# A change to a kernel

A Trainium2 kernel in raw Bass. Each change is traced through the code before it is run; then its result is given, and at the end why.

## The inputs

From the reference program:

~~~python
D_MODEL = 1024
BATCH = 1
SEQ = 512
DEPTH = 2
DEC_BATCH = 8
DEC_SEQ = 4
PAST_LEN = 4096
PAGE_SIZE = 128
N_MIXERS = 2
N_LRU = (DEPTH + 1) // 2
N_GDN = DEPTH // 2
CONV_W = 4
LRU_WIDTH = D_MODEL
LRU_BLOCKS = 4
LRU_BW = LRU_WIDTH // LRU_BLOCKS
LRU_C = 8.0
GDN_HEADS = 8
GDN_DK = 128
GDN_DV = 128
GDN_QK = GDN_HEADS * GDN_DK
GDN_VW = GDN_HEADS * GDN_DV
GDN_CONV_DIM = 2 * GDN_QK + GDN_VW
GDN_IN_DIM = GDN_CONV_DIM + GDN_VW + 2 * GDN_HEADS
GDN_CHUNK = 64
MEM_LEN = 256
XA_HEADS = 4
XA_HD = D_MODEL // XA_HEADS
D_FF = 3 * D_MODEL
N_EXPERTS = 8
TOP_K = 2
D_FF_EXPERT = D_FF // 2
DN_ALPHA = (2 * DEPTH) ** 0.25
DN_BETA = (8 * DEPTH) ** -0.25
LN_EPS = 1e-5
RMS_EPS = 1e-6
kernel_name = "hybrid_rglru_gdn_memxattn_decode_step"
~~~

The reference program's inputs, by name, type and shape:

~~~text
x_prompt: float32 [1, 512, 1024]
x_sample: float32 [8, 4, 1024]
mem_prompt: float32 [1, 256, 1024]
state_lru_h: float32 [1, 8, 1024]
state_lru_conv: float32 [1, 8, 3, 1024]
state_gdn_s: float32 [1, 8, 8, 128, 128]
state_gdn_conv: float32 [1, 8, 3, 3072]
cache_mem_k: float32 [2, 8, 256, 4, 256]
cache_mem_v: float32 [2, 8, 256, 4, 256]
ln_g: float32 [2, 3, 1024]
ln_b: float32 [2, 3, 1024]
xa_wq: float32 [2, 1024, 1024]
xa_wk: float32 [2, 1024, 1024]
xa_wv: float32 [2, 1024, 1024]
xa_wo: float32 [2, 1024, 1024]
lru_w_in: float32 [1, 1024, 2048]
lru_conv_w: float32 [1, 4, 1024]
lru_conv_b: float32 [1, 1024]
lru_gate_w: float32 [1, 4, 256, 512]
lru_gate_b: float32 [1, 4, 512]
lru_lambda: float32 [1, 1024]
lru_w_out: float32 [1, 1024, 1024]
gdn_w_in: float32 [1, 1024, 4112]
gdn_conv_w: float32 [1, 4, 3072]
gdn_a_log: float32 [1, 8]
gdn_dt_bias: float32 [1, 8]
gdn_norm_g: float32 [1, 128]
gdn_w_out: float32 [1, 1024, 1024]
ffn_w_gu: float32 [1, 1024, 6144]
ffn_w_down: float32 [1, 3072, 1024]
moe_router: float32 [1, 1024, 8]
moe_w_gu: float32 [1, 8, 1024, 3072]
moe_w_down: float32 [1, 8, 1536, 1024]
~~~

## The kernel

This version passes the check below. Parts that the changes do not touch are left out, as marked.

~~~python
import concourse.bass as bass
from concourse import mybir
from contextlib import ExitStack
P = 128
D, KT = 1024, 8
TP, NB, TS = 512, 8, 4
NS = NB * TS
T = TP + NS
HT = T // 2
CW, HIST = 4, 3
EXTP = HIST + TP
SEG = HIST + TS
# ... lines 13 to 16 left out
GH, C, NC = 8, 128, 4
NT = NC + 1
NE, FF, FT = 8, 1536, 12
HALVES = 2
# ... lines 21 to 28 stand in the diff
WIDE = 4
SPLITS = 4
TBANK = (5, 6, 7, 0, 1, 2, 3, 5, 6, 7)
EARLY = 3
BLK = 4
ALPHA = float((2 * NL) ** 0.25)
LRU_C = 8.0
RAW, SPLIT, PIECES = 4, 2, 4
RING, PAIRS = 3, NB
# ... lines 38 to 43 stand in the diff
    _in[_r % 2] += _n
    _out += _n
    IN_BY.append(_in[_r % 2])
    OUT_BY.append(_out)
_COLS = [("lcw", 8 * 4), ("lcb", 8), ("lgb", 16), ("lam", 8), ("h0", 64), ("lhist", 192),
         ("lng", 48), ("lnb", 48), ("gcw", 96), ("ng", 1), ("router", 64), ("wba", 128),
# ... lines 50 to 55 left out
_TABS = [("ident", 128), ("ones", 128), ("mincl", 128), ("levels", LEVELS * 128), ("smincl", 32), ("smask", NB)]
# ... lines 57 to 80 left out
    start, before = chain.base + chain.k, chain.total
# ... lines 82 to 95 left out
def trunk(nc, I, O):
    F, R = mybir.dt.float32, mybir.dt.float32r
    ALU, ACT, AX = mybir.AluOpType, mybir.ActivationFunctionType, mybir.AxisListType
    MUL, ADD, SUB = ALU.mult, ALU.add, ALU.subtract
    ds = bass.ds
    with ExitStack() as ctx:
# ... lines 102 to 108 left out
        flat = lambda v: v.rearrange("p a b -> p (a b)")
# ... lines 110 to 122 left out
        lnsq = sb("lnsq", [P, 2, T])
        lnr = sb("lnr", [P, T])
        ps = ctx.enter_context(nc.psum_tensor("ps", [P, 8, 512], F))
# ... lines 126 to 130 left out
        rows_y = nc.dram_tensor("rows_y", (ROWS, D), F, kind="Internal").ap()
# ... lines 132 to 146 left out
        def pc(name, a=0, b=None):
            lo, hi = PO[name]
            return par[:, lo + a:(hi if b is None else lo + b)]
# ... lines 150 to 152 left out
        ident, ones = tc("ident"), tc("ones")
# ... lines 154 to 163 left out
        ld_x, ld_par, ld_tab = sem("ld_x"), sem("ld_par"), sem("ld_tab")
# ... lines 165 to 187 left out
        r_pe, r_act, r_dve = sem("r_pe"), sem("r_act"), sem("r_dve")
# ... lines 189 to 195 left out
        m_sent, m_in, m_x, m_xe = sem("m_sent"), [sem("m_in0"), sem("m_in1")], sem("m_x"), sem("m_xe")
# ... lines 197 to 199 left out
        m_sum, SUM = lru_dve, 6 * BLK
# ... lines 201 to 204 left out
        m_silu, m_h, m_yt, m_tr, m_ye, m_out = (sem("m_silu"), sem("m_h"), sem("m_yt"), sem("m_tr"),
                                                sem("m_ye"), sem("m_out"))
        c_in_y, c_stat, c_rstd, c_norm, c_tr, c_ev = ([sem(f"c_in_y{t}") for t in range(NT)], sem("c_stat"),
                                                      sem("c_rstd"), sem("c_norm"), sem("c_tr"), sem("c_ev"))
# ... lines 209 to 277 left out
        A_p, A_pt = tk(4, MEM), tk(MT, TP)
        A_own = tk(KT, NB * NS)
        A_diag = A_own.rearrange("p g (b c) -> p g b c", b=NB)
        A_st = flat(A_pt).rearrange("p (a b) -> p a b", b=MEM)
# ... lines 282 to 284 left out
        own = bass.AP(A_own.tensor, A_own.offset, [A_own.ap[0], [NB * NS, KT], [NS + TS, NB], [1, TS]])
        crossed = ps[:, 3, 0:2 * P].rearrange("p (a h t) -> p h a t", a=2, h=XH)
        high, low = (v[:, :, TP:T].rearrange("p (h a) t -> p h a t", a=2) for v in (xh, xl))
# ... lines 288 to 290 left out
        R_i = tk(NT, 8).bitcast(mybir.dt.uint32)
        R_f, R_w, R_g, R_o, R_row = tk(NT, 8), tk(NT, 2), tk(NT, NE), tk(NT, NE), tk(T)
        R_over = tk(1).bitcast(mybir.dt.int32)
        R_sel, R_cum, R_sl, R_tmp = tk(NT + 1, 8), tk(NT + 1, 8), tk(NT, 8), tk(NT, 8)
# ... lines 295 to 298 left out
        R_at = tk(2, NT)
        R_slot = tk(2, NT).bitcast(mybir.dt.uint32)
        M_tri = tk(P)
        C_st, C_mv, C_rs, C_nb = tk(NT, 12), tk(NT, 2), tk(NT, 1), tk(NT, 1)
        M_half, M_sum, M_hf = tk(2, CMAX), tk(2, CMAX), tk(2, CMAX)
        tk(-(M_hf.offset - work[:, :].offset) % 8)
        M_x1 = tk(2 * KT * CMAX)
        M_hs = tk(2 * FT * CMAX)
# ... lines 307 to 312 stand in the diff
                return (moe_x0, moe_x1)[r % 2][:, 0:2 * KT * c].rearrange("p (k a c) -> p k a c", a=2, c=c)
            return (flat(x), M_x1)[r % 2][:, 0:KT * c].rearrange("p (k c) -> p k c", c=c)
        def hidden_of(r):
            c = CAPS[r]
            if r < WIDE:
# ... lines 318 to 320 left out
        T_x, M_in, M_y = tk(NT, D), [tk(2, D), tk(2, D)], tk(2, D)
        M_s, M_yt = tk(2, CMAX), tk(2, CMAX)
        tk = carve(moe_x, 2 * KT * T)
        Y_in = [(tk(D), tk(D)) for _ in range(NC)] + [(M_in[0][:, 0, :], M_in[0][:, 1, :])]
# ... lines 325 to 337 left out
        tk = carve(flat(x), KT * T)
# ... lines 339 to 345 left out
        G_spread = flat(G_t)
        spread = [G_spread[:, i * NB * NS:(i + 1) * NB * NS].rearrange("p (b c) -> p b c", b=NB) for i in range(2)]
        own_s = [bass.AP(v.tensor, v.offset, [v.ap[0], [NS + TS, NB], [1, TS]]) for v in spread]
        G_strips = [v[:, 0:2, :] for v in G_dt]
        G_sq, G_qg = lnsq[:, 0, :], lnsq[:, 1, :]
        G_ors = lnr
# ... lines 352 to 355 left out
        def _(sp):
            def load(t, offset, shift, lo=0, hi=RAW):
                for j in range(lo, hi):
# ... lines 359 to 362 left out
                    sp.dma_start(raw[:, j:j + 1, :, :], I["weights"][ds(t * RAW + (j + shift), 1)].rearrange(
# ... lines 364 to 370 left out
            def cache(l):
                for i in range(RING, PAIRS):
                    sp.wait_ge(c_used, PAIRS * l + i - RING + 1)
                    sp.dma_start(A_ring[i % RING], I["cache"][l, 2 * i:2 * i + 2].rearrange("i p c -> p i c")).then_inc(
# ... lines 375 to 377 left out
            sp.dma_start(x[:, :, :], I["xT"]).then_inc(ld_x, 16)
# ... lines 379 to 398 left out
            sp.wait_ge(r_dve, ORDER)
            held = [sp.value_load(R_ki[0:1, r:r + 1], min_val=0, max_val=NE - 1) for r in range(NE)]
            def expert_slot(n):
                r, q = divmod(n, 36)
                j = (S_MOE + n) % RAW
                sp.dma_start(raw[:, j:j + 1, :, :], I["weights"][ds(held[r] * 36 + (W_MOE + q), 1)].rearrange(
# ... lines 405 to 408 left out
            sp.wait_ge(r_dve, COUNTED)
# ... lines 410 to 414 left out
            with sp.Else():
                for n in range(RAW, NE * 36):
                    if n - RAW < WIDE * 36:
# ... lines 418 to 424 left out
        def _(pool):
            nc.gpsimd.memset(flat(lnsq)[:, 0:D], 0.0).then_inc(zeroed, 1)
            pool.wait_ge(ld_tab, 16)
            one_col = tc("ones", 0, 1).to_broadcast((P, KT * P // PIECES))
            def split(t, first, offset):
                for j in range(RAW):
# ... lines 431 to 433 left out
                    for q in range(PIECES):
                        k0, k1 = q * KT // PIECES, (q + 1) * KT // PIECES
                        nc.gpsimd.tensor_tensor(flat(h1[:, k0:k1]), flat(r1[:, k0:k1]), one_col, MUL).then_inc(pool_hi, 1)
                    for q in range(PIECES):
                        k0, k1 = q * KT // PIECES, (q + 1) * KT // PIECES
                        pool.wait_ge(pool_hi, PIECES * t * RAW + (PIECES * (j - offset) + q + 1))
                        low = nc.gpsimd.tensor_tensor(flat(l1[:, k0:k1]), flat(r1[:, k0:k1]), flat(h1[:, k0:k1]).bitcast(F), SUB)
# ... lines 441 to 454 left out
            pool.wait_ge(r_dve, COUNTED)
# ... lines 456 to 458 left out
            with pool.Else():
                pool.wait_ge(zero_st, 16 * ZEROS)
                pool.wait_ge(r_dve, SLOTTED)
                for tt in range(NT):
                    n = P if tt < NC else NS
                    pool.wait_ge(t_h, NT + tt + 1)
                    for m in range(2):
                        nc.gpsimd.indirect_dma_start(
                            out=rows_x, out_offset=bass.IndirectOffsetOnAxis(ap=R_slot[0:n, m, tt:tt + 1], axis=0),
                            in_=T_x[0:n, tt, :], in_offset=None).then_inc(m_sent, 16)
                pool.wait_ge(m_sent, 16 * 2 * NT)
                def fetch(r):
                    c, b = CAPS[r], BASE[r]
                    if r >= 2:
                        pool.wait_ge(m_x, r - 1)
# ... lines 474 to 476 left out
                def hidden_parts(r, f):
                    c, n = CAPS[r], r * FT + f
# ... lines 479 to 482 left out
                    nc.gpsimd.tensor_tensor(own[:, f, 1, :], M_hf[:, f % 2, 0:c], own[:, f, 0, :].bitcast(F), SUB).then_inc(m_hp, 1)
                for r in range(3):
                    fetch(r)
                for f in range(FT - 1):
                    hidden_parts(0, f)
                for r in range(NE):
                    c, b = CAPS[r], BASE[r]
# ... lines 490 to 495 stand in the diff
                        pool.dma_start(rows_y[b + P:b + c, :], M_y[2 * P - c:P, 1, :]).then_inc(m_out, 16)
                    if r + 3 < NE:
                        fetch(r + 3)
# ... lines 499 to 511 stand in the diff
            mm = nc.tensor.matmul
            def lin_steps(slot, direct, par_, i, ah, al, fresh=None, per=6, signals=(ln_xh, ln_xl)):
                pe.wait_ge(w_split, slot + (1 - direct))
                c = 0
# ... lines 516 to 566 left out
            def layer_norm(n):
# ... lines 568 to 575 left out
                for h in range(2):
                    last = mm(ps[:, 6 + h, 0:HT], ones, lnsq[:, 0, h * HT:(h + 1) * HT], start=True, stop=True)
                last.then_inc(ln_sum, 1)
                pe.wait_ge(z_sq, n + 1)
                for h in range(2):
                    last = mm(ps[:, 4 + h, 0:HT], ones, lnsq[:, 1, h * HT:(h + 1) * HT], start=True, stop=True)
# ... lines 582 to 585 left out
            def last_norm(n):
                pe.wait_ge(z_sum, n + 1)
                for h in range(2):
                    last = mm(ps[:, 4 + h, 0:HT], ones, lnsq[:, 0, h * HT:(h + 1) * HT], start=True, stop=True)
                last.then_inc(ln_sum, 1)
                for k in range(KT):
                    pe.wait_ge(ln_sq, k + 1)
                    for h in range(2):
                        last = mm(ps[:, 6 + h, 0:HT], ones, lnsq[:, k % 2, h * HT:(h + 1) * HT],
# ... lines 595 to 880 left out
            def head(h):
# ... lines 882 to 890 left out
                nc.tensor.transpose(ps[0:NS, 7, 320:320 + NS], G_sbl[0:NS, :], ident[0:NS, 0:NS]).then_inc(d_pt, 1)
# ... lines 892 to 966 left out
            for v in range(1, LEVELS):
                last = nc.tensor.transpose(ps[:, 5 + v // 4, (v % 4) * P:(v % 4 + 1) * P], tc("levels", v * P, (v + 1) * P), ident)
# ... lines 969 to 985 left out
            def turn_tokens(lo, hi):
                for i in range(lo, hi):
                    hf, tt = divmod(i, NT)
# ... lines 989 to 991 left out
                    for k in range(4):
                        last = nc.tensor.transpose(ps[0:w, TBANK[i], k * P:(k + 1) * P], x[:, 4 * hf + k, tt * P:tt * P + w], ident)
                    last.then_inc(t_tr, 1)
            for k in range(KT):
                pe.wait_ge(ln_x, KT * 4 + k + 1)
                for tt in range(NT):
                    n = P if tt < NC else NS
                    last = mm(ps[0:n, tt, 0:NE], x[:, k, tt * P:tt * P + n], pc("router", 8 * k, 8 * k + 8),
                              start=(k == 0), stop=(k == KT - 1))
                if k == KT - 1:
                    last.then_inc(r_pe, 1)
# ... lines 1003 to 1005 left out
            pe.wait_ge(r_dve, LOADED)
            turn_tokens(EARLY, EARLY + 4)
            pe.wait_ge(r_act, TRIANGLE)
            pe.wait_ge(r_dve, CHOSEN)
            mm(ps[:, 4, 0:(NT + 1) * 8], M_tri, R_sel.rearrange("p a b -> p (a b)"), start=True, stop=False)
            mm(ps[:, 4, 0:(NT + 1) * 8], ones, R_cum.rearrange("p a b -> p (a b)"), start=False, stop=True).then_inc(r_pe, 1)
            turn_tokens(EARLY + 4, 2 * NT)
            def expert_rows(r):
                c = CAPS[r]
                pe.wait_ge(m_in[r % 2], IN_BY[r])
                if r:
                    pe.wait_ge(m_ye, KT * (r - 1))
                for k in range(KT):
                    o = (k % 2) * CMAX
                    last = nc.tensor.transpose(ps[:, 4 + k // 2, o:o + P], M_in[r % 2][:, 0, k * P:(k + 1) * P], ident)
                    if c > P:
                        last = nc.tensor.transpose(ps[:, 4 + k // 2, o + c - P:o + c], M_in[r % 2][:, 1, k * P:(k + 1) * P], ident)
                last.then_inc(m_x, 1)
            def turn(r, d):
                c = CAPS[r]
                pe.wait_ge(m_yt, KT * r + d + 1)
                if d >= 2:
                    pe.wait_ge(m_ye, KT * r + d - 1)
                elif d == 0 and r + 1 < NE:
                    if r + 1 < WIDE:
                        pe.wait_ge(m_xl, XL + KT // 2 * (r + 2))
                    else:
                        pe.wait_ge(m_xe, KT // 2 * (r + 2))
                last = nc.tensor.transpose(ps[:, 4 + d % 2, 0:P], M_yt[:, d % 2, 0:P], ident)
# ... lines 1035 to 1040 stand in the diff
                pe.wait_ge(m_xe, KT // 2 * (r + 1))
                for q in range(24):
                    slot, g, j = e36 + q, q // 4, q % 4
                    if j % 2 == 0:
                        ge(pe, m_h, (r - WIDE) * FT + g * 2 + (j // 2 - 1))
                    if r == WIDE and q in (0, 2):
# ... lines 1047 to 1049 left out
                        last = mm(ps[:, j // 2, (j % 2) * c:(j % 2 + 1) * c], raw[:, slot % RAW, k, :], own[:, k, :],
                                  start=(k == 0), stop=(k == KT - 1))
                    last.then_inc(w_used, 1)
                    if q == 1 and r == WIDE:
# ... lines 1054 to 1059 stand in the diff
                for q in range(KT * FT):
                    d, f = divmod(q, FT)
                    slot, k = e36 + 24 + q // KT, q % KT
                    if k == 0:
# ... lines 1064 to 1077 left out
            def wide_expert(r):
                own, hid, base = rows_of(r), hidden_of(r), r * 36
                pe.wait_ge(m_xl, XL + KT // 2 * (r + 1))
                for q in range(24):
                    f, j = q // 2, q % 2
                    if j == 0:
                        if r or f >= 2:
                            pe.wait_ge(m_sum, SUM + r * FT + f - 1)
# ... lines 1086 to 1095 left out
                for q in range(KT * FT):
# ... lines 1097 to 1100 left out
                    if q == 0:
                        pe.wait_ge(m_sum, SUM + r * FT + FT - 1)
                    elif f == 0 and d == 2:
                        pe.wait_ge(m_sum, SUM + r * FT + FT)
# ... lines 1105 to 1113 left out
            pe.wait_ge(r_dve, COUNTED)
            over = pe.value_load(R_over[0:1, 0:1], min_val=0, max_val=1)
            with pe.If(over > 0):
                pe.wait_ge(r_dve, GATES)
                for tt in range(NC):
                    nc.tensor.transpose(ps[0:NE, 5, tt * P:(tt + 1) * P], R_gp[:, tt, :], ident)
                nc.tensor.transpose(ps[0:NE, 6, 0:NS], R_gp[0:NS, NC, :], ident[0:NS, 0:NS]).then_inc(r_pe, 1)
                pe.wait_ge(r_row, 2)
                experts(NE, S_MOE, 32, HALVES, 5)
                pe.wait_ge(f_y, KT * (HALVES + NE))
                last_norm(5)
            with pe.Else():
                expert_rows(0)
# ... lines 1127 to 1134 stand in the diff
                        if tt >= 2:
                            pe.wait_ge(c_ev, 2 * (tt - 2) + hf + 1)
                        for k in range(4):
                            last = nc.tensor.transpose(ps[:, b, k * P:k * P + n], T_x[0:n, tt, (4 * hf + k) * P:(4 * hf + k + 1) * P],
                                                       ident[0:n, 0:n])
                        last.then_inc(c_tr, 1)
            pe.end_ifs()
        @nc_block.scalar
        def _(act):
            A = nc.scalar.activation
            s = Serial(act, act_chain)
            act.dma_start(A_mem, I["memT"].rearrange("p (a b) -> p a b", b=MEM)).then_inc(mem_in, 16)
            act.wait_ge(mem_in, 16)
            act.dma_start(tab[:, :], I["tables"]).then_inc(ld_tab, 16)
            act.dma_start(par[:, :], I["params"]).then_inc(ld_par, 16)
            lgw = I["lru_gate"]
# ... lines 1151 to 1164 left out
            act.wait_ge(ld_x, 16)
# ... lines 1166 to 1172 left out
            for i in range(ZEROS):
                n = min(P, ROWS - i * P)
                act.dma_start(rows_x[i * P:i * P + n, :], flat(lnsq)[0:n, 0:D]).then_inc(zero_st, 16)
            act.wait_ge(ld_par, 16)
            act.wait_ge(ld_tab, 16)
            def squares(n):
                act.preload_act_table_set("natural_log_exp_and_others")
                for t in range(KT):
# ... lines 1181 to 1186 left out
                    s(A(lnr[:, :] if t else lnsq[:, 1, :], x[:, t, :], ACT.Square), z_pw, KT * n + t + 1)
            def upper(n, k):
                act.wait_ge(ln_n, n * KT + k + 1)
                s(A(xh[:, k, :], x[:, k, :], ACT.Identity, bias=pc("lnb", n * 8 + k, n * 8 + k + 1),
                    scale=pc("lng", n * 8 + k, n * 8 + k + 1)), ln_xh, n * KT + k + 1)
            def result(n, k):
                act.wait_ge(ln_n, n * KT + k + 1)
                s(A(x[:, k, :], x[:, k, :], ACT.Identity, bias=pc("lnb", n * 8 + k, n * 8 + k + 1),
                    scale=pc("lng", n * 8 + k, n * 8 + k + 1)), ln_x, n * KT + k + 1)
            def layer_norm(n):
                lo, hi = KV1_AT[n] if n in KV1_AT else (0, 0)
                act.wait_ge(ln_sum, n + 1)
                s(A(two(lnsq[:, 0, :]), pair(3), ACT.Square, scale=D ** -0.5), z_mean, n + 1)
# ... lines 1200 to 1202 left out
                s(A(lnr[:, :], lnr[:, :], ACT.Ln, bias=pc("eps5"), scale=1.0 / D))
                s(A(lnr[:, :], lnr[:, :], ACT.Exp, scale=-0.5), ln_std, n + 1)
# ... lines 1205 to 1214 left out
            def last_norm(n):
                act.preload_act_table_set("natural_log_exp_and_others")
                for k in range(KT):
# ... lines 1218 to 1220 left out
                    s(A(lnsq[:, k % 2, :], x[:, k, :], ACT.Square), ln_sq, k + 1)
                act.wait_ge(ln_var, n + KT)
                s(A(two(lnr[:, :]), pair(3), ACT.Ln, bias=pc("eps5"), scale=1.0 / D))
                s(A(lnr[:, :], lnr[:, :], ACT.Exp, scale=-0.5), ln_std, n + 1)
# ... lines 1225 to 1232 left out
            def piece(l, i):
                act.dma_start(A_ring[i], I["cache"][l, 2 * i:2 * i + 2].rearrange("i p c -> p i c")).then_inc(c_in[i], 16)
# ... lines 1235 to 1295 left out
            def sigmoid(b):
                ge(act, lru_dve, 6 * (b - 1) + 6)
                for g in range(4):
                    act.wait_ge(lru_gate_full, 4 * b + g + 1)
                    dst = (L_r, L_i)[g // 2]
# ... lines 1301 to 1384 left out
            def rows(h):
                ge(act, d_at, h)
                for r, dst in enumerate((G_gc, G_be)):
                    act.dma_start(dst, I["scratch"][r, h:h + 1, :].to_broadcast((P, T))).then_inc(d_row, 16)
            def history(h):
                ge(act, d_conv, 3 * (h - 1) + 1)
                act.dma_start(G_hist, I["gdn_hist"][h].rearrange("p (a b) -> p a b", a=3)).then_inc(d_hist, 16)
# ... lines 1392 to 1411 left out
            def state_in(h):
                ge(act, d_sout, 32 * h)
                act.dma_start(G_s0, I["gdn_s0"][h].rearrange("p (a b) -> p a b", a=NB)).then_inc(d_s0, 16)
# ... lines 1415 to 1435 left out
            for r in range(2):
                act.dma_start(I["scratch"][r], B_r[r][0:GH, :]).then_inc(row_st, 16)
# ... lines 1438 to 1523 left out
            act.dma_start(A_mem, I["memT"].rearrange("p (a b) -> p a b", b=MEM)).then_inc(mem_in, 16)
# ... lines 1525 to 1528 left out
            for i in range(RING):
                piece(1, i)
            attention(1)
            act.wait_ge(out_done, 128)
# ... lines 1533 to 1538 stand in the diff
                act.wait_ge(t_tr, i + 1)
                s(A(T_x[0:w, tt, 512 * hf:512 * hf + 512], ps[0:w, TBANK[i], :], ACT.Copy), t_h, i + 1)
            act.wait_ge(r_dve, DIFFERENCE)
            s(A(R_w[:, :, 0:1], R_w[:, :, 0:1], ACT.Exp), r_act, EXPONENT)
            def expert_rows(r):
                c = CAPS[r]
                act.wait_ge(m_x, r + 1)
                own = rows_of(r)
                for i in range(KT // 2):
                    s(A(own[:, 2 * i:2 * i + 2, 0, :] if r < WIDE else own[:, 2 * i:2 * i + 2, :],
                        ps[:, 4 + i, 0:2 * CMAX].rearrange("p (a b) -> p a b", b=CMAX)[:, :, 0:c], ACT.Copy),
                      m_xe, KT // 2 * r + i + 1)
            def evict(r, d):
# ... lines 1552 to 1556 left out
                s(A(M_yt[:, d % 2, 0:CAPS[r]], ps[:, 2 + d % 2, 0:CAPS[r]], ACT.Copy), m_yt, r * KT + d + 1)
            def expert(r):
                c, e12, e36 = CAPS[r], r * FT, S_MOE + r * 36
                for f in range(FT):
                    act.wait_ge(w_used, e36 + 2 * f + 2)
                    ge(act, m_h, e12 - WIDE * FT + f - 1)
# ... lines 1563 to 1567 left out
            def high_weights(n):
                if n < WIDE * 36:
# ... lines 1570 to 1573 left out
            def wide_expert(r):
                c, e12, base = CAPS[r], r * FT, r * 36
                own = hidden_of(r)
                for f in range(FT):
# ... lines 1578 to 1584 left out
                    act.wait_ge(m_sum, SUM + e12 + f + 1)
# ... lines 1586 to 1600 left out
                        s(A(M_half[:, d % 2, 0:c], ps[:, d % 4, c:2 * c], ACT.Copy), m_half, HALF + r * PER + FT + d + 1)
                        d += 1
                    high_weights(base + n + SPLITS)
            act.wait_ge(r_dve, COUNTED)
# ... lines 1605 to 1617 stand in the diff
                    s(A(xh[:, k, :], x[:, k, :], ACT.Copy), ln_xh, KT * (NLN - 2) + k + 1)
                act.wait_ge(r_row, 2)
                act.dma_start(I["scratch"][0], R_row[0:NE, :]).then_inc(row_st, 16)
                act.wait_ge(row_st, 48)
                def gate_row(e, first):
                    if not first:
                        act.wait_ge(f_h, (e + HALVES) * FT)
                    act.dma_start(F_g, I["scratch"][0, ds(e, 1), :].to_broadcast((P, T))).then_inc(g_in, 16)
# ... lines 1626 to 1638 left out
            with act.Else():
# ... lines 1640 to 1643 left out
                for r in range(NE):
                    (wide_expert if r < WIDE else expert)(r)
                act.preload_act_table_set("natural_log_exp_and_others")
                for tt in range(NT):
                    n = P if tt < NC else NS
                    act.wait_ge(c_stat, tt + 1)
                    s(A(C_rs[0:n, tt, :], C_mv[0:n, tt, 1:2], ACT.Ln, bias=pc("eps5")[0:n, :]))
# ... lines 1651 to 1656 left out
        def _(dve):
            V = nc.vector
            s = Serial(dve, dve_chain)
            def split_low(dst, src, hi, sm, val):
                s(V.tensor_tensor(dst, src, hi.bitcast(F), SUB), sm, val)
# ... lines 1662 to 1666 left out
            def layer_norm(n):
                def centre(k):
                    s(V.scalar_tensor_tensor(two(x[:, k, :]), pair(3), -1.0 / D, two(x[:, k, :]), MUL, ADD))
# ... lines 1670 to 1672 left out
                s(V.tensor_tensor(two(lnr[:, :]), pair(2), two(lnsq[:, 0, :]), SUB))
                s(V.tensor_scalar(lnr[:, :], lnr[:, :], 0.0, None, ALU.max), z_var, n + 1)
                centre(1)
                dve.wait_ge(ln_std, n + 1)
                for k in range(KT):
                    if k >= 2:
                        centre(k)
                    s(V.tensor_tensor(x[:, k, :], x[:, k, :], lnr[:, :], MUL), ln_n, n * KT + k + 1)
# ... lines 1681 to 1684 left out
            def last_norm(n):
# ... lines 1686 to 1688 left out
                for k in range(KT):
                    s(V.scalar_tensor_tensor(two(x[:, k, :]), pair(2), -1.0 / D, two(x[:, k, :]), MUL, ADD), ln_d, k + 1)
                dve.wait_ge(ln_std, n + 1)
                for k in range(KT):
                    s(V.tensor_tensor(x[:, k, :], x[:, k, :], lnr[:, :], MUL), ln_n, n * KT + k + 1)
            def add_tile(t, n):
                if t:
                    s(V.tensor_tensor(lnsq[:, 0, :], x[:, 0, :] if t == 1 else lnsq[:, 0, :], x[:, t, :], ADD),
                      *((z_sum, n + 1) if t == KT - 1 else ()))
            def add_square(t, n):
                if t:
                    dve.wait_ge(z_pw, KT * n + t + 1)
                    add = V.tensor_tensor(lnsq[:, 1, :], lnsq[:, 1, :], lnr[:, :], ADD)
                    s(add, *((z_acc, (KT - 2) * n + t) if t < KT - 1 else (z_sq, n + 1)))
            def residual(slot, n):
                done = (0, 1, 1, 2, 3)[n]
                for t in range(8):
                    if n == 3:
                        s(V.tensor_tensor(x[:, t, :], xh[:, t, :].bitcast(F), xl[:, t, :].bitcast(F), ADD))
# ... lines 1708 to 1972 left out
            def head(h):
# ... lines 1974 to 2023 left out
                for c in range(NC):
                    dve.wait_ge(d_o, h * NC + (c + 1))
                    if c:
                        s(V.scalar_tensor_tensor(G_s[:, c % 2, :], G_s[:, (c + 1) % 2, :], G_eg[:, p, c * P + P - 1:c * P + P],
                                                 ps[:, 4, c * P:(c + 1) * P], MUL, ADD), d_s, h * NC + (c + 1))
# ... lines 2029 to 2051 left out
            for r in range(NE):
                s(V.memset(R_limit[:, r:r + 1], 8.0 * CAPS[r]))
                s(V.memset(R_base[:, r:r + 1], BASE[r] - 1.0))
# ... lines 2055 to 2060 left out
            dve.wait_ge(r_pe, LOGITS)
            s(V.tensor_copy(R_l[:, 0:NC, :], ps[:, 0:NC, 0:NE]))
            s(V.tensor_copy(R_l[0:NS, NC, :], ps[0:NS, NC, 0:NE]), r_dve, LOADED)
            for tt in range(NT):
                s(V.max(R_m[:, tt, :], R_l[:, tt, :]))
                s(V.max_index(R_i[:, tt, :], R_m[:, tt, :], R_l[:, tt, :]))
            s(V.tensor_tensor(R_w[:, :, 0:1], R_m[:, :, 1:2], R_m[:, :, 0:1], SUB), r_dve, DIFFERENCE)
            s(V.tensor_copy(R_f, R_i))
            iob = pc("iota").unsqueeze(1).to_broadcast((P, NT, 8))
            for m, dst in ((0, R_g), (1, R_o)):
                s(V.tensor_tensor(dst, iob, R_f[:, :, m:m + 1].to_broadcast((P, NT, 8)), ALU.is_equal))
            s(V.tensor_tensor(R_sel[:, 0:NC, :], R_g[:, 0:NC, :], R_o[:, 0:NC, :], ADD))
            s(V.tensor_tensor(R_sel[0:NS, NC, :], R_g[0:NS, NC, :], R_o[0:NS, NC, :], ADD))
            s(V.tensor_copy(R_cum[:, 1, :], R_sel[:, 0, :]))
            for u in range(1, NT):
                s(V.tensor_tensor(R_cum[:, u + 1, :], R_cum[:, u, :], R_sel[:, u, :], ADD), *((r_dve, CHOSEN) if u == NT - 1 else ()))
            dve.wait_ge(r_pe, RANKS)
            s(V.scalar_tensor_tensor(R_key, ps[:, 4, NT * 8:(NT + 1) * 8], 8.0, pc("iota"), MUL, SUB))
            s(V.max(R_km, R_key))
            s(V.max_index(R_ki, R_km, R_key), r_dve, ORDER)
            s(V.tensor_tensor(R_ov, R_km, R_limit, ALU.is_gt))
            s(V.tensor_reduce(R_over, R_ov, AX.X, ALU.max), r_dve, COUNTED)
            s(V.tensor_copy(R_kf, R_ki))
            s(V.tensor_tensor(R_perm, R_kf.unsqueeze(1).to_broadcast((P, NE, 8)),
                              pc("iota").unsqueeze(2).to_broadcast((P, NE, 8)), ALU.is_equal))
            s(V.tensor_tensor(R_pb, R_perm, R_base.unsqueeze(1).to_broadcast((P, NE, 8)), MUL))
            s(V.tensor_reduce(R_start, R_pb, AX.X, ADD))
            s(V.tensor_tensor(R_sl[:, 0:NC, :], ps[:, 4, 0:NC * 8].rearrange("p (a b) -> p a b", b=8),
                              R_start.unsqueeze(1).to_broadcast((P, NC, 8)), ADD))
            s(V.tensor_tensor(R_sl[0:NS, NC, :], ps[0:NS, 4, NC * 8:NT * 8], R_start[0:NS, :], ADD))
            for m, src in ((0, R_g), (1, R_o)):
                s(V.tensor_tensor(R_tmp, R_sl, src, MUL))
                s(V.tensor_reduce(R_at[:, m, :], R_tmp, AX.X, ADD))
            s(V.tensor_copy(R_slot, R_at), r_dve, SLOTTED)
            dve.wait_ge(r_act, EXPONENT)
# ... lines 2096 to 2101 stand in the diff
                if d == 0 and r:
                    dve.wait_ge(m_out, OUT_BY[r - 1])
                s(V.tensor_copy(M_y[:, 0:n, d * P:(d + 1) * P], ps[:, 4 + d % 2, 0:n * P].rearrange("p (a b) -> p a b", b=P)),
                  m_ye, r * KT + d + 1)
            def expert(r):
                c, e12, own = CAPS[r], r * FT, hidden_of(r)
                for f in range(FT):
                    dve.wait_ge(m_silu, e12 + f + 1)
                    s(V.tensor_tensor(own[:, f, :], M_s[:, f % 2, 0:c], ps[:, f % 2, c:2 * c], MUL), m_h, e12 - WIDE * FT + f + 1)
                    if f == 0 and r == WIDE:
# ... lines 2112 to 2117 stand in the diff
                if n < WIDE * 36:
                    slot = S_MOE + n
                    dve.wait_ge(m_wh, WH + n + 1)
                    s(V.tensor_tensor(moe_wl[:, n % SPLITS], raw[:, slot % RAW], moe_wh[:, n % SPLITS].bitcast(F), SUB), m_wl, WL + n + 1)
            def low_rows(r):
                if r < WIDE:
                    c, own = CAPS[r], rows_of(r)
                    for i in range(KT // 2):
                        dve.wait_ge(m_xe, KT // 2 * r + i + 1)
                        s(V.tensor_tensor(own[:, 2 * i:2 * i + 2, 1, :],
                                          ps[:, 4 + i, 0:2 * CMAX].rearrange("p (a b) -> p a b", b=CMAX)[:, :, 0:c],
                                          own[:, 2 * i:2 * i + 2, 0, :].bitcast(F), SUB), m_xl, XL + KT // 2 * r + i + 1)
            def wide_expert(r):
                c, e12, base = CAPS[r], r * FT, r * 36
                own = hidden_of(r)
                for f in range(FT):
# ... lines 2134 to 2137 left out
                    s(V.tensor_tensor(M_sum[:, :, 0:c], ps[:, 2 * (f % 2):2 * (f % 2) + 2, 0:c], M_half[:, :, 0:c], ADD), m_sum, SUM + e12 + f + 1)
# ... lines 2139 to 2150 left out
                s(V.tensor_tensor(own[:, f, 1, :], M_hf[:, f % 2, 0:c], own[:, f, 0, :].bitcast(F), SUB), m_hp, HP0 + 2 * (e12 + f + 1))
# ... lines 2152 to 2156 left out
                for n in range(24, 36):
                    if d < KT and n + 1 == 24 + ((d + 1) * FT + KT - 1) // KT:
# ... lines 2159 to 2163 left out
                        s(V.tensor_tensor(M_yt[:, d % 2, 0:c], ps[:, d % 4, 0:c], M_half[:, d % 2, 0:c], ADD), m_yt, r * KT + d + 1)
# ... lines 2165 to 2169 left out
            with dve.If(over > 0):
# ... lines 2171 to 2173 left out
                for m, dst in ((0, R_g), (1, R_o)):
                    s(V.tensor_tensor(dst, dst, R_w[:, :, 1 - m:2 - m].to_broadcast((P, NT, NE)), MUL))
                s(V.tensor_tensor(R_g, R_g, R_o, ADD))
                for tt in range(NT):
                    s(V.tensor_tensor(R_mix[:, tt, :].rearrange("p (r e) -> p r e", e=NE),
                                      R_perm.rearrange("p e r -> p r e"),
                                      R_g[:, tt, :].unsqueeze(1).to_broadcast((P, NE, NE)), MUL))
                s(V.tensor_reduce(R_gp, R_mix.rearrange("p t (r e) -> p t r e", e=NE), AX.X, ADD), r_dve, GATES)
                dve.wait_ge(r_pe, TURNED)
                s(V.tensor_copy(R_row[0:NE, 0:TP], ps[0:NE, 5, :]), r_row, 1)
                s(V.tensor_copy(R_row[0:NE, TP:T], ps[0:NE, 6, 0:NS]), r_row, 2)
                experts(NE, S_MOE, HALVES, True, 5)
# ... lines 2186 to 2193 stand in the diff
                    if r == WIDE:
                        dve.wait_ge(m_sent, 16 * 2 * NT)
                        for tt in range(NT):
                            n = P if tt < NC else NS
                            s(V.tensor_scalar(T_x[0:n, tt, :], T_x[0:n, tt, :], ALPHA, None, MUL))
# ... lines 2199 to 2208 stand in the diff
                def normalise(tt):
                    n = P if tt < NC else NS
# ... lines 2211 to 2216 stand in the diff
                        statistics(tt + 1)
# ... lines 2218 to 2223 stand in the diff
    import numpy as np
    import concourse.bacc as bacc
    from concourse.bass_utils import run_bass_kernel_spmd as run
    g = {k: np.asarray(v) for k, v in inputs.items()}
# ... lines 2228 to 2264 left out
    put("lng", g["ln_g"].reshape(NLN, KT, P).transpose(2, 0, 1))
    put("lnb", g["ln_b"].reshape(NLN, KT, P).transpose(2, 0, 1))
# ... lines 2267 to 2277 left out
    tab[:, TO["ident"][0]:TO["ident"][1]] = i == j
# ... lines 2279 to 2290 left out
    ins = {
        "xT": feat(np.concatenate([g["x_prompt"].reshape(TP, D), g["x_sample"].reshape(NS, D)], 0)),
        "weights": weights, "params": par, "tables": tab, "lru_gate": gw,
        "places": np.broadcast_to(np.arange(CAP, dtype=np.float32), (P, CAP)),
# ... lines 2295 to 2305 left out
    I = {k: nc.dram_tensor(k, v.shape, f32, kind="ExternalInput").ap() for k, v in ins.items()}
    O = {k: nc.dram_tensor("out_" + k, v, f32, kind="ExternalOutput").ap() for k, v in outs.items()}
    I["scratch"] = nc.dram_tensor("scratch", (2, GH, T), f32, kind="Internal").ap()
    trunk(nc, I, O)
# ... lines 2310 to 2322 left out
~~~

## The check

Each version is built for the chip and then run in the instruction-level simulator with its race detector on. The run must end, and the outputs must be finite and agree with the reference within bounds. A version can fail by a data race, a semaphore race, a deadlock, NaN or inf, wrong values, a read of memory that it has not written, or a refusal by the build. The simulator fills memory that was never written with NaN and refuses most reads of bytes that still belong to an earlier tile.

## Change 1, to the kernel above

~~~diff
--- before.py
+++ after.py
@@ -21,8 +21,8 @@
 KV1_AT = {0: (0, 4), 1: (4, 8), 2: (8, 12), 3: (12, 16)}
 LEVELS = 7
 SLEVELS = 2
-CAP = 192
 CAPS = (208, 192, 168, 160, 144, 136, 128, 128)
+CAP = max(CAPS)
 CMAX = max(CAPS)
 BASE = tuple(sum(CAPS[:r]) for r in range(8))
 ROWS = sum(CAPS)
@@ -38,6 +38,7 @@
 SLOTS = 16 + 8 + 4 * 8 + HALVES * 36 + GH * 4 + 8 + 4 * 8 + NE * 36
 NEG = -1.0e30
 ZEROS = -(-ROWS // P)
+SHARED, SHARED_T = 6, 2
 IN_BY, OUT_BY, _in, _out = [], [], [0, 0], 0
 for _r in range(NE):
     _n = 16 * (2 if CAPS[_r] > P else 1)
@@ -307,6 +308,12 @@
         moe_x0 = nc.alloc_sbuf_tensor_at("moe_x0", [P, 2 * KT * CMAX], R, offset=base_x)
         moe_x1 = nc.alloc_sbuf_tensor_at("moe_x1", [P, 2 * KT * CMAX], R, offset=base_work + 4 * (M_x1.offset - work[:, :].offset))
         moe_hs = nc.alloc_sbuf_tensor_at("moe_hs", [P, 2 * FT * CMAX], R, offset=base_work + 4 * (M_hs.offset - work[:, :].offset))
+        IOTA = flat(lnsq)[:, 6 * P:6 * P + CAP]
+        Z_share = flat(lnsq)[:, 0:NT * P].rearrange("p (t c) -> p t c", c=P)
+        Z_tmp = flat(lnsq)[:, NT * P:NT * P + P]
+        Z_turned = lnr
+        Z_at, Z_w, Z_wl = R_g.rearrange("p a b -> p (a b)")[:, 0:2 * NT].rearrange("p (m t) -> p m t", m=2), R_f.rearrange("p a b -> p (a b)")[:, 0:2 * NT].rearrange("p (m t) -> p m t", m=2), R_o.rearrange("p a b -> p (a b)")[:, 0:2 * NT].rearrange("p (m t) -> p m t", m=2)
+        Z_slot = R_i.rearrange("p a b -> p (a b)")[:, 0:2 * NT].rearrange("p (m t) -> p m t", m=2)
         def rows_of(r):
             c = CAPS[r]
             if r < WIDE:
@@ -490,6 +497,8 @@
                     if r + 1 < WIDE:
                         for f in range(2):
                             hidden_parts(r + 1, f)
+                    if r == NE - 1:
+                        continue
                     pool.wait_ge(m_ye, KT * (r + 1))
                     pool.dma_start(rows_y[b:b + P, :], M_y[:, 0, :]).then_inc(m_out, 16)
                     if c > P:
@@ -499,13 +508,14 @@
                     if r + 1 < WIDE:
                         for f in range(2, FT - 1):
                             hidden_parts(r + 1, f)
-                pool.wait_ge(m_out, OUT_BY[NE - 1])
+                pool.wait_ge(m_x, NE)
+                pool.wait_ge(m_out, OUT_BY[NE - 2])
                 for tt in range(NT):
                     n = P if tt < NC else NS
                     for m in range(2):
                         nc.gpsimd.indirect_dma_start(
-                            out=Y_in[tt][m][0:n, :], out_offset=None, in_=rows_y,
-                            in_offset=bass.IndirectOffsetOnAxis(ap=R_slot[0:n, m, tt:tt + 1], axis=0)).then_inc(c_in_y[tt], 16)
+                            out=Y_in[tt][m][0:n, :], out_offset=None, in_=rows_y[0:BASE[NE - 1], :],
+                            in_offset=bass.IndirectOffsetOnAxis(ap=Z_slot[0:n, m, tt:tt + 1], axis=0)).then_inc(c_in_y[tt], 16)
             pool.end_ifs()
         @nc_block.tensor
         def _(pe):
@@ -1035,6 +1045,21 @@
                 if c > P:
                     last = nc.tensor.transpose(ps[:, 4 + d % 2, P:2 * P], M_yt[:, d % 2, c - P:c], ident)
                 last.then_inc(m_tr, 1)
+            def turn_shares():
+                pe.wait_ge(r_dve, SHARED + 1)
+                pe.wait_ge(m_xe, KT // 2 * NE)
+                for tt in range(NT):
+                    n = P if tt < NC else NS
+                    last = nc.tensor.transpose(ps[:, 6 + tt // NC, (tt % NC) * P:(tt % NC) * P + n], Z_share[0:n, tt, :], ident[0:n, 0:n])
+                last.then_inc(r_pe, 1)
+            def last_products(tt):
+                n = P if tt < NC else NS
+                for hf in range(2):
+                    if tt >= 2:
+                        pe.wait_ge(c_stat, tt - 1)
+                    last = mm(ps[0:n, 4 + 2 * (tt % 2) + hf, :], Z_turned[:, tt * P:tt * P + n], M_y[:, 0, 512 * hf:512 * hf + 512],
+                              start=True, stop=True)
+                last.then_inc(r_pe, 1)
             def expert(r):
                 c, e12, e36 = CAPS[r], r * FT, S_MOE + r * 36
                 own, hid = rows_of(r), hidden_of(r)
@@ -1054,6 +1079,8 @@
                         turn(r - 1, KT - 2)
                     if q == 3 and r:
                         turn(r - 1, KT - 1)
+                    if q == 5 and r == NE - 1:
+                        turn_shares()
                 if r + 1 < NE:
                     expert_rows(r + 1)
                 pe.wait_ge(m_h, (r - WIDE + 1) * FT)
@@ -1127,8 +1154,14 @@
                 for r in range(NE):
                     (wide_expert if r < WIDE else expert)(r)
                 turn(NE - 1, KT - 1)
+                pe.wait_ge(r_dve, SHARED + 2)
+                pe.wait_ge(m_ye, KT * NE)
+                last_products(0)
+                last_products(1)
                 for tt in range(NT):
                     n = P if tt < NC else NS
+                    if tt + 2 < NT:
+                        last_products(tt + 2)
                     pe.wait_ge(c_norm, tt + 1)
                     for hf in range(2):
                         b = 2 * (tt % 2) + hf
@@ -1533,6 +1566,7 @@
             s(A(M_tri, tc("mincl"), ACT.Exp), r_act, TRIANGLE)
             squares(4)
             layer_norm(4)
+            act.dma_start(IOTA, I["places"]).then_inc(ld_x, 16)
             for i in range(2 * NT):
                 hf, tt = divmod(i, NT)
                 w = P if tt < NC else NS
@@ -1605,13 +1639,15 @@
             over = act.value_load(R_over[0:1, 0:1], min_val=0, max_val=1)
             def columns(tt):
                 n = P if tt < NC else NS
-                for hf in range(2):
+                for hf in range(2 if tt < NC - 1 else 1):
                     act.wait_ge(c_tr, 2 * tt + hf + 1)
                     for i in range(4):
                         k = 4 * hf + i
                         s(A(x[:, k, tt * P:tt * P + n], ps[:, 2 * (tt % 2) + hf, i * P:i * P + n], ACT.Identity,
                             bias=pc("lnb", 40 + k, 41 + k), scale=pc("lng", 40 + k, 41 + k)),
-                          *((c_ev, 2 * tt + hf + 1) if i == 3 else ()))
+                          *((c_ev, 2 * tt + hf + (1 if tt < NC else 0)) if i == 3 else ()))
+                if tt >= NC - 1:
+                    act.wait_ge(m_sum, SUM + WIDE * FT + tt - NC + 2)
                 act.dma_start(O["y"][:, :, tt * P:tt * P + n], x[:, :, tt * P:tt * P + n]).then_inc(out_done, 16)
             with act.If(over > 0):
                 for k in range(KT):
@@ -2096,6 +2132,27 @@
             s(V.tensor_scalar(R_w[:, :, 1:2], R_w[:, :, 0:1], 1.0, None, ADD))
             s(V.reciprocal(R_w[:, :, 1:2], R_w[:, :, 1:2]))
             s(V.tensor_tensor(R_w[:, :, 0:1], R_w[:, :, 0:1], R_w[:, :, 1:2], MUL))
+            def combine(tt):
+                n = P if tt < NC else NS
+                z = T_x[0:n, tt, :]
+                dve.wait_ge(c_in_y[tt], 32)
+                for m in range(2):
+                    s(V.scalar_tensor_tensor(z, Y_in[tt][m][0:n, :], Z_w[0:n, m, tt:tt + 1], z, MUL, ADD))
+            def shares():
+                rw = R_w.rearrange("p t m -> p m t")
+                for m in range(2):
+                    s(V.tensor_scalar(Z_at[:, m, :], R_at[:, m, :], float(BASE[NE - 1]), None, SUB))
+                    s(V.tensor_scalar(Z_wl[:, m, :], Z_at[:, m, :], 0.0, None, ALU.is_ge))
+                    s(V.tensor_tensor(Z_wl[:, m, :], Z_wl[:, m, :], rw[:, 1 - m, :], MUL))
+                    s(V.tensor_tensor(Z_w[:, m, :], rw[:, 1 - m, :], Z_wl[:, m, :], SUB))
+                    s(V.tensor_scalar(R_tmp.rearrange("p a b -> p (a b)")[:, m * NT:(m + 1) * NT], R_at[:, m, :], BASE[NE - 1] - 1.0, None, ALU.min))
+                s(V.tensor_copy(Z_slot, R_tmp.rearrange("p a b -> p (a b)")[:, 0:2 * NT].rearrange("p (m t) -> p m t", m=2)))
+                for tt in range(NT):
+                    n = P if tt < NC else NS
+                    for m, dst in ((0, Z_share[0:n, tt, :]), (1, Z_tmp[0:n, :])):
+                        s(V.tensor_scalar(dst, IOTA[0:n, 0:P], Z_at[0:n, m, tt:tt + 1], Z_wl[0:n, m, tt:tt + 1], ALU.is_equal, MUL))
+                    s(V.tensor_tensor(Z_share[0:n, tt, :], Z_share[0:n, tt, :], Z_tmp[0:n, :], ADD),
+                      *((r_dve, SHARED + 1) if tt == NT - 1 else ()))
             def turned(r, d):
                 n = 2 if CAPS[r] > P else 1
                 dve.wait_ge(m_tr, r * KT + d + 1)
@@ -2112,6 +2169,12 @@
                         turned(r - 1, KT - 2)
                     if f == 1 and r:
                         turned(r - 1, KT - 1)
+                    if r == NE - 1 and f == 4:
+                        dve.wait_ge(r_pe, SHARED_T + 1)
+                        s(V.tensor_copy(Z_turned[:, 0:TP], ps[:, 6, :]))
+                        s(V.tensor_copy(Z_turned[:, TP:T], ps[:, 7, 0:NS]), r_dve, SHARED + 2)
+                    if r == NE - 1 and f >= FT - NT:
+                        combine(f - (FT - NT))
                 for d in range(KT - 1):
                     turned(r, d)
             def low_weights(n):
@@ -2186,8 +2249,10 @@
                 last_norm(5)
             with dve.Else():
                 s = Serial(dve, dve_chain2)
+                dve.wait_ge(ld_x, 32)
                 for n in range(SPLITS):
                     low_weights(n)
+                shares()
                 low_rows(0)
                 for r in range(NE):
                     (wide_expert if r < WIDE else expert)(r)
@@ -2199,10 +2264,9 @@
                 turned(NE - 1, KT - 1)
                 def statistics(tt):
                     n = P if tt < NC else NS
-                    z = T_x[0:n, tt, :]
-                    dve.wait_ge(c_in_y[tt], 32)
-                    for m in range(2):
-                        s(V.scalar_tensor_tensor(z, Y_in[tt][m][0:n, :], R_w[0:n, tt, 1 - m:2 - m], z, MUL, ADD))
+                    dve.wait_ge(r_pe, SHARED_T + tt + 2)
+                    z = T_x[0:n, tt, :].rearrange("p (a b) -> p a b", b=512)
+                    s(V.tensor_tensor(z, z, ps[0:n, 4 + 2 * (tt % 2):6 + 2 * (tt % 2), :], ADD))
                     for i in range(2):
                         s(V.bn_stats(C_st[0:n, tt, 6 * i:6 * i + 6], T_x[0:n, tt, 512 * i:512 * i + 512]))
                     s(V.bn_aggr(C_mv[0:n, tt, :], C_st[0:n, tt, :]), c_stat, tt + 1)
@@ -2211,6 +2275,14 @@
                     dve.wait_ge(c_rstd, tt + 1)
                     s(V.tensor_scalar(T_x[0:n, tt, :], T_x[0:n, tt, :], C_mv[0:n, tt, 0:1], C_rs[0:n, tt, :], SUB, MUL),
                       c_norm, tt + 1)
+                def half_columns(tt):
+                    n = P if tt < NC else NS
+                    dve.wait_ge(c_tr, 2 * tt + 2)
+                    for i in range(4):
+                        k = 4 + i
+                        s(V.tensor_scalar(x[:, k, tt * P:tt * P + n], ps[:, 2 * (tt % 2) + 1, i * P:i * P + n],
+                                          pc("lng", 40 + k, 41 + k), pc("lnb", 40 + k, 41 + k), MUL, ADD),
+                          *((m_sum, SUM + WIDE * FT + tt - NC + 2) if i == 3 else ()))
                 statistics(0)
                 for tt in range(NT):
                     if tt + 1 < NC:
@@ -2218,6 +2290,8 @@
                     normalise(tt)
                     if tt + 1 == NC:
                         statistics(NC)
+                half_columns(NC - 1)
+                half_columns(NC)
             dve.end_ifs()
 N_OUT = 2 + 2 * NL + 2 + NT
 def kernel(**inputs):
~~~

### Trace

1. Inventory of the hunks, in order.
 - Constants: `CAP = max(CAPS)` = 208; `SHARED, SHARED_T = 6, 2`.
 - Aliases: `IOTA`, `Z_share`, `Z_tmp` in `lnsq`; `Z_turned = lnr`; `Z_at`, `Z_w`, `Z_wl`, `Z_slot` in `R_g`, `R_f`, `R_o`, `R_i`.
 - Pool: no `rows_y` store for r = 7; the gathers wait `m_x` 8 and `OUT_BY[6]`, and index `rows_y[0:1136]` by `Z_slot`.
 - PE: `turn_shares` (banks 6, 7) and `last_products` (banks 4 to 7), both on `r_pe`.
 - ACT: IOTA load on `ld_x`; `columns` leaves half of tiles 3 and 4 to DVE and waits on `m_sum`.
 - DVE: `combine`, `shares`, the copy to `Z_turned`, `statistics` adding PSUM, `half_columns`.

2. Sizes. `lnsq` flat has 2*544 = 1088 columns. `Z_share` takes 0..640, `Z_tmp` 640..768 and `IOTA` 768..976. These are disjoint and inside. `I["places"]` is (P, CAP) = 128 x 208, the shape of `IOTA`. `Z_turned[:, TP:T]` ends at 544, the width of `lnr`.

3. Does the IOTA DMA overwrite live `lnsq[:, 1, :]`? PE reads it under `z_sq` into banks 4 and 5. DVE then reads `pair(2)`, and with it `lnsq[:, 0, :]`, before signalling `z_var`. ACT needs that result for `Ln` on `lnr`, and `result`/`upper` wait on `ln_n`, which DVE raises later still. The DMA follows `layer_norm(4)` on ACT, so every reader is done.

4. `ld_x`: the x load gives 16 and IOTA gives 16 more. ACT executed `act.wait_ge(ld_x, 16)` long before issuing the second, so the early waits are met by the first alone. DVE's `wait_ge(ld_x, 32)` needs both DMAs complete, as the Trainium skill asks for the full count per DMA. In the `over > 0` branch nothing printed waits for IOTA before `last_norm` reuses `lnsq`. That path matters only if some expert exceeds its capacity, and the printed lines do not give the counts.

5. Arithmetic of `shares`. `BASE[7]` = 208+192+168+160+144+136+128 = 1136. `R_at` is an absolute row, so `Z_at` = row - 1136 is 0..127 for the last expert and negative otherwise. `Z_wl` = (Z_at >= 0)*w, and `Z_w` = w - Z_wl. The weight index `1 - m` matches the removed `R_w[0:n, tt, 1 - m:2 - m]`. `R_tmp` = min(row, 1135) becomes `Z_slot`. A last-expert token fetches row 1135 with weight 0, and expert 6 (c = 128) writes rows 1008..1135, so that row is initialised.

6. Aliases of `R_*`. `R_g` and `R_o` are last read by the `R_tmp` products before SLOTTED in this branch; `R_i` and `R_f` earlier. `R_tmp` is read into `R_at` before its reuse. All are on DVE under `Serial`. `R_slot`, still used by Pool's scatter, is untouched.

7. Semaphore values. The printed `r_dve` events are LOADED, DIFFERENCE, CHOSEN, ORDER, COUNTED, SLOTTED: six. `SHARED + 1` = 7 and `SHARED + 2` = 8 follow. GATES sits in the other branch. `r_pe` has LOGITS and RANKS: two. `turn_shares` makes 3, and `last_products(tt)` makes 4 + tt. DVE waits `SHARED_T + 1` = 3 and `SHARED_T + tt + 2` = 4 + tt. The counts agree.

8. `turn_shares` at r = 7, q = 5. Banks 6 and 7 were last used by `expert_rows(7)`, and `m_xe` 32 means ACT has read them. `turn` uses 4 and 5, the gate/up products use `j // 2` = 0 and 1, and the down projections 2 and 3. Four 128-wide transposes fill bank 6, and 32 columns go to bank 7. DVE at f = 4 waits `r_pe` 3 and copies exactly those. PE at q = 5 needs only an early `m_h` of this expert, so no cycle with f = 4 exists.

9. Does the earlier gather overwrite something? It used to wait for all stores; now it runs during expert 7. `Y_in` lies in `moe_x` (8 x 1024 of 8704 columns), with the fifth pair in `M_in[0]`. `M_in[0]` was last transposed for r = 6, before `m_x` 8. The carve lines for `moe_wh` and `moe_wl` are not printed. If they share `moe_x`, their last reader is PE in expert 3, and `m_x` 8 is incremented by a PE transpose issued in expert 6; matmuls complete in program order on TensorE, by the Trainium skill. The narrow rows use `flat(x)` and `M_x1`. The hidden carve is partly left out, though `M_hs` has its own space.

10. Is `Z_slot` ready for Pool? Pool has waited `m_ye` 56, incremented by DVE after `shares` in its serial order. The stores of experts 0..6 are covered by `OUT_BY[6]`, a cumulative full count.

11. `combine` at f = 7..11 handles tiles 0..4. The gather needs `m_ye` 56, which DVE gives at f = 1 with `turned(6, KT - 1)`. PE raised `m_x` 8 before expert 7, so the wait on `c_in_y[tt]` 32 ends. `T_x` was scaled by ALPHA at r = WIDE, after `m_sent`.

12. `last_products`. `m_ye` 64 means `M_y[:, 0, :]` holds all 128 rows of expert 7 and banks 4, 5 are drained. `turned(7, 0)` waits `OUT_BY[6]`, so the DMA reads of `M_y` are over. `r_dve` 8 drains banks 6, 7. Tile 2 reuses 4, 5 after `c_stat` 1; tile 3 reuses 6, 7 after `c_stat` 2; tile 4 after `c_stat` 3. The product `Z_turned.T @ M_y` gives [n, 512], one bank each. DVE's add has one PSUM input, within the one-PSUM-input rule.

13. The tail for a cycle. PE iteration 0 issues `last_products(2)` on `c_stat` 1. DVE's `statistics(2)` needs `r_pe` 6, which that supplies. Iteration 2 issues tile 4 on `c_stat` 3, before `c_norm` 3; DVE's `statistics(4)` needs `r_pe` 8. Nothing waits backwards.

14. `c_ev`: tiles 0..2 give 1..6, tile 3 gives 2*3+0+1 = 7, and tile 4 gives 2*4+0+0 = 8. PE's largest wait is 2*2+1+1 = 6. `m_sum` ends the wide experts at SUM + 48, and `half_columns` makes 49 and 50, the values ACT waits for.

15. ACT in `columns(3)` waits for SUM + 49, and DVE posts it after `normalise(4)`, which needs `c_rstd` 5. Is `c_rstd` 5 posted first? The loop lines after the `Ln` are left out. If `columns` trails by one tile, it is; if `columns(3)` ran in trip 3, there would be a cycle. The four or so hidden lines before the next block suit the trailing form, but this stays unproved.

16. Banks in the tail: ACT reads bank 2 (tile 3) and bank 0 (tile 4), while DVE reads 3 and 1 after `c_tr` 8 and 10. They write x slices 0..3 and 4..7, and the output DMA waits for `m_sum`. Scale and bias are `lng` then `lnb` with MUL, ADD, matching ACT's affine.

17. Weighing. No printed line shows a certain fault. The riskiest new access is the gather into `Y_in` during expert 7, closed by `pool.wait_ge(m_x, NE)`. The remaining doubt is the hidden ACT loop order and the overflow branch. The forecast is a pass.

Verdict before the run: it passes the check (chance of passing: 79 in 100).

### Result

The version passed the check. It also gave the right result on a Trainium2 chip.

## Why change 1 passed

A near version deadlocked:

~~~text
DeadlockException: Deadlock detected!
simulate(): machine quiescent with 5 timeline(s) still parked — deadlock:
  The program has branches, so an instruction said to be still to come may never run.
  Core 0: ACT is stuck at I-25610 (EventSemaphore, just before kernel.py:1651): c_ev (Sem198) is 8 and must be >= 9. Everything found on this core that adds to it has run; ACT I-25608 (Activation, kernel.py:1646) is the last in program order.
[cut]
~~~

From that version to this one:

~~~diff
--- before.py
+++ after.py
@@ -1646,5 +1646,5 @@
                         s(A(x[:, k, tt * P:tt * P + n], ps[:, 2 * (tt % 2) + hf, i * P:i * P + n], ACT.Identity,
                             bias=pc("lnb", 40 + k, 41 + k), scale=pc("lng", 40 + k, 41 + k)),
-                          *((c_ev, 2 * tt + hf + 1) if i == 3 else ()))
+                          *((c_ev, 2 * tt + hf + (1 if tt < NC else 0)) if i == 3 else ()))
                 if tt >= NC - 1:
                     act.wait_ge(m_sum, SUM + WIDE * FT + tt - NC + 2)
~~~

The easiest place to break was the numbering of `c_ev`. `columns` now runs `for hf in range(2 if tt < NC - 1 else 1)`, so tiles 0 to 2 raise it six times, tile 3 once and tile 4 once: eight increments. The named target must equal that running count. Tile 3 gives 2*3 + 0 + 1 = 7. Tile 4 skips the half that tile 3 handed to DVE, so its target is 2*4 + 0 + 0 = 8, which `(1 if tt < NC else 0)` supplies.

The near version kept `2 * tt + hf + 1` and named 9 for tile 4. Its message shows the result: ACT waits for `c_ev` at 9, the value is 8, and everything that adds to it has run. By the printed hunk's line count, kernel.py:1651 is the `O["y"]` store in `columns`. PE's largest printed wait on `c_ev` is 6, so PE was not asking for 9. That `s` makes ACT wait for the named target before going on is likely; `Serial` is not printed. The other four parked timelines are cut from the message.

The deciding rule, that a wait may not exceed all increments that can come, follows from code and message.

The trace in hindsight. The forecast was right. Step 14 decided it: it gives 7 for tile 3 and 8 for tile 4, equal to six, seven and eight increments. It tested these only against PE's wait of 6 and did not name ACT's own wait on the target, where the near version stuck. Step 15 rested on left-out lines and guessed that `columns` trails by one tile; the run's end settles that no cycle arises there. Step 9 rested partly on unprinted carves; the pass and the right chip result show no fault from them in this run. The overflow branch in step 4 stays untested: the near version's message has `c_ev` at 8, and `columns` raises it only after `c_tr`, which the printed PE lines raise only under `pe.Else()`.

To carry over. When a change moves some of an engine's signalled operations to another engine, recount the increments that remain and compare every later target, including one that the same engine may wait on itself.
